# A change to a kernel

A Trainium2 kernel in raw Bass. Each change is traced through the code before it is run; then its result is given, and at the end why.

## The inputs

From the reference program:

~~~python
D_MODEL = 1024
BATCH = 1
SEQ = 512
DEPTH = 2
N_A_LAYERS = DEPTH // 2
N_B_LAYERS = DEPTH - N_A_LAYERS
HEAD_DIM = 64
SB_HEADS = D_MODEL // HEAD_DIM
NSA_HEADS = D_MODEL // HEAD_DIM
NSA_KV_GROUPS = 4
NSA_HPG = NSA_HEADS // NSA_KV_GROUPS
CMP_LEN = 32
CMP_STRIDE = 16
CMP_HIDDEN = 256
SEL_LEN = 64
SEL_TOPK = 16
WINDOW = 512
D_FF = 4 * D_MODEL
ROPE_THETA = 500000.0
ROT_DIM = HEAD_DIM // 4
Q_BLOCK = 128
NORM_EPS = 1e-5
NEG = -1e30
FORCED_SCORE = 1e6
DEPTH_2 = 1
N_META = 16
GRID_W = 64
EPS = 1e-6
A_HEADS = 8
A_HEAD_DIM = 64
A_QK_WIDTH = A_HEADS * 2 * A_HEAD_DIM
A_V_WIDTH = A_HEADS * 2 * A_HEAD_DIM
B_HEADS = 8
B_KV_HEADS = 2
B_GROUP = B_HEADS // B_KV_HEADS
B_HEAD_DIM = 128
B_Q_WIDTH = B_HEADS * B_HEAD_DIM
B_KV_WIDTH = B_KV_HEADS * B_HEAD_DIM
ROPE_THETA_2 = 10000.0
SPLITS = (A_QK_WIDTH, A_QK_WIDTH, A_V_WIDTH, B_Q_WIDTH, B_KV_WIDTH, B_KV_WIDTH, D_MODEL, D_MODEL)
IN_WIDTH = sum(SPLITS)
N_EXPERTS = 16
EXPERT_FF = 512
CAPACITY_FACTOR = 2
def setup_inputs(seed=0):
    out = dict(first_inputs(seed))
    for name, value in second_inputs(seed + 1).items():
        if name != "x":
            out[name + "_2"] = value
    return out
def setup_inputs(seed=0):
    import zlib
    import numpy as np
    out = dict(_drawn_inputs(seed))
    spreads = {}
    factors = {'kv_norm': 8.0,
     'nsa_gate_b': 3.86,
     'g_mix_2': 3.503,
     'lambda_q1_2': 8.0,
     'lambda_k1_2': 3.312,
     'lambda_q2_2': 2.902,
     'g_subln_2': 5.089,
     'g_qnorm_2': 8.0,
     'g_knorm_2': 8.0,
     'g_ffn_2': 3.475}
    for name, (base, spread) in spreads.items():
        noise = np.random.default_rng([zlib.crc32(name.encode()), seed]).standard_normal(out[name].shape)
        drawn = base * np.exp(spread * noise) if base else spread * noise
        out[name] = __import__('jax').numpy.asarray(drawn.astype(out[name].dtype))
    for name, factor in factors.items():
        out[name] = (out[name] * factor).astype(out[name].dtype)
    return out
~~~

## The kernel

This version passes the check below. Parts that the changes do not touch are left out, as marked.

~~~python
from contextlib import ExitStack, contextmanager
# ... lines 2 to 8 stand in the diff
KT = D // P
SEQ = 512
QT = SEQ // P
META = 16
L2 = SEQ + META
T2 = QT + 1
CH2 = L2 // 2
# ... lines 16 to 22 stand in the diff
CAUSAL_AT = [sum(CAUSAL_COLS[:i]) for i in range(QT)]
CAUSAL = sum(CAUSAL_COLS)
GROUPS = 4
# ... lines 26 to 32 left out
PROB_AT = [0, P, 3 * P, 6 * P]
# ... lines 34 to 40 left out
O_TAIL = 128
EXPERTS, CAP, EXPERT_FF = 16, 2 * L2 // 16, 512
# ... lines 43 to 46 left out
class Tally:
    def __init__(self, sem):
        self.sem, self.n, self.turn, self.per, self.start = sem, 0, None, 0, 0
    def inc(self, ins):
        ins.then_inc(self.sem, 1)
        self.n += 1
# ... lines 53 to 55 left out
def loop(eng, count, **per):
    tallies = per.pop("tallies", [])
    with eng.Fori(0, count) as turn:
        for t, k in tallies:
            t.turn, t.per, t.start = turn, k, t.n
        yield turn
        for t, k in tallies:
            assert t.n - t.start == k, (t.n - t.start, k)
            t.n, t.turn = t.start + k * count, None
class Ring:
# ... lines 66 to 68 left out
    def load(self, sp, name, sources, turns=1):
# ... lines 70 to 73 left out
        for j, s in enumerate(sources):
            slot = (self.at + j) % RING
            waits.append((slot, self.loads[slot], per[slot] + 1))
            per[slot] += s is not None
        self.plan[name] = [(slot, base, k, per[slot]) for slot, base, k in waits]
        def turn_loads(turn):
            for j, s in enumerate(sources):
                if s is None:
                    continue
                slot = (self.at + j) % RING
                sp.wait_ge(self.free, self.at + turn * n + j + 1)
                dst, src = s(self.tile[:, slot, :], turn)
                sp.dma_start(dst, src).then_inc(self.loaded[slot], 16)
# ... lines 87 to 92 left out
        for slot in range(RING):
            self.loads[slot] += per[slot] * turns
    def wait(self, pe, name, j, turn=0):
        slot, base, k, per = self.plan[name][j]
        pe.wait_ge(self.loaded[slot], (turn * per + base + k) * 16)
        return self.tile[:, slot, :]
def cols_tile(w, n_tile):
    def source(slot, turn):
        return (slot.rearrange("p (k n) -> p k n", n=P),
                w[:, bass.ds(n_tile(turn) * P, P)].rearrange("(k p) n -> p k n", p=P))
    return source
def rows_tiles(w, row_tile, col, width=512):
    k = D // width
    def source(slot, turn):
        return (slot.rearrange("p (k n) -> p k n", n=width),
                w[bass.ds(row_tile(turn) * P, k * P), bass.ds(col(turn), width)].rearrange("(k p) n -> p k n", p=P))
    return source
def build_program(nc, A, C, out):
    ctx = ExitStack()
    with ctx:
        def sb(name, shape, dt=F32, stack=ctx):
            return stack.enter_context(nc.sbuf_tensor(name, shape, dt))
        def sem(name):
            return ctx.enter_context(nc.semaphore(name))
        h = sb("h", [P, T2, D])
        xT = sb("xT", [P, KT, L2])
        ring_tile = sb("ring_tile", [P, RING, D])
# ... lines 120 to 122 left out
        gains = sb("gains", [P, 7, KT])
        ssq = sb("ssq", [P, T2])
# ... lines 125 to 130 stand in the diff
        st = ExitStack()
        qT = sb("qT", [P, 2, SEQ], stack=st)
# ... lines 133 to 139 left out
        past01 = sb("past01", [P, P], stack=st)
        past_neg = sb("past_neg", [P, P], stack=st)
# ... lines 142 to 149 stand in the diff
        blocks = sb("blocks", [P, 2, CMP_KT, GROUPS * N_CMP], stack=st)
        pos_rows = sb("pos_rows", [2 * CMP_KT, P], stack=st)
# ... lines 152 to 184 left out
        st = ExitStack()
# ... lines 186 to 214 left out
        st = ExitStack()
# ... lines 216 to 233 left out
        pick_no = sb("pick_no", [CAP, EXPERTS], U32, stack=st)
        no_get = sb("no_get", [CAP, 2, 1], U32, stack=st)
        no_put = sb("no_put", [CAP, 2, 1], U32, stack=st)
        aff_now = sb("aff_now", [CAP, 2, 1], stack=st)
        xs = sb("xs", [CAP, 2, D], stack=st)
# ... lines 239 to 241 left out
        hid_T = sb("hid_T", [P, 2, FT, CAP], stack=st)
        ys = sb("ys", [CAP, 2, D], stack=st)
# ... lines 244 to 249 stand in the diff
        h_upd = sem("h_upd")
        dve_step, act_step = sem("dve_step"), sem("act_step")
        norm_sq, norm_ms, norm_sd, norm_xn, norm_tp, norm_ev = (sem(f"norm_{s}") for s in ("sq", "ms", "sd", "xn", "tp", "ev"))
# ... lines 253 to 259 stand in the diff
        cmp_blk, cmp_mm, cmp_uu, cmp_ee, cmp_hh, cmp_kv, cmp_out = (
            sem(f"cmp_{s}") for s in ("blk", "mm", "uu", "ee", "hh", "kv", "out"))
        gate_mm, gate_x, gate_in = (sem(f"gate_{s}") for s in ("mm", "x", "in"))
        ns_grp, ns_q, ns_qe, ns_s, ns_m, ns_p, ns_f, ns_tt, ns_t, ns_o, ns_oe = (
            sem(f"ns_{s}") for s in ("grp", "q", "qe", "s", "m", "p", "f", "tt", "t", "o", "oe"))
        b2_in, b2_T, b2_ready = sem("b2_in"), sem("b2_T"), sem("b2_ready")
        lam_d, lam_e = sem("lam_d"), sem("lam_e")
        df_pj, df_pe, df_s, df_m, df_p, df_f, df_tt, df_t, df_o, df_sq, df_ms, df_v, df_sd, df_oe = (
            sem(f"df_{s}") for s in ("pj", "pe", "s", "m", "p", "f", "tt", "t", "o", "sq", "ms", "v", "sd", "oe"))
        br_mm, br_sig, br_m = (sem(f"br_{s}") for s in ("mm", "sig", "m"))
        gq_b, gq_br, gq_x, gq_sd, gq_s, gq_m, gq_p, gq_f, gq_tt, gq_t, gq_o, gq_oe = (
            sem(f"gq_{s}") for s in ("b", "br", "x", "sd", "s", "m", "p", "f", "tt", "t", "o", "oe"))
        moe_in, u_row, h_out, y_in = (sem(s) for s in ("moe_in", "u_row", "h_out", "y_in"))
        ex_done = sem("ex_done")
        u_out = [sem(f"u_out{k}") for k in range(2)]
        ex_x = [sem(f"ex_x{k}") for k in range(2)]
        rt_l, rt_x, rt_e, rt_a, rt_at, rt_s, rt_st, rt_oh, rt_pk, rt_in = (
            sem(f"rt_{s}") for s in ("l", "x", "e", "a", "at", "s", "st", "oh", "pk", "in"))
        ex_no, ex_xt, ex_xe, ex_gu, ex_sg, ex_h, ex_ht, ex_he, ex_y, ex_ye, ex_out = (
            sem(f"ex_{s}") for s in ("no", "xt", "xe", "gu", "sg", "h", "ht", "he", "y", "ye", "out"))
        ring = Ring(ring_tile, loaded, slot_free)
        NSA_CONST = 16 * 10
        B2_CONST, MOE_CONST = 16 * 12, 16 * 3
        NORM_TILES = [QT] * 6 + [T2] * 2 + [QT]
# ... lines 284 to 299 stand in the diff
            sp.wait_ge(out_sem, 16)
        ALL_CONST = 16 * (QT + 4 + 7)
        @block.sync
        def _(sp):
# ... lines 304 to 306 left out
            for dst, src in ((ident, C["ident"]), (tri_neg, C["tri_neg"]), (past01, C["past01"]), (past_neg, C["past_neg"])):
                sp.dma_start(dst[:, :], src[:, :]).then_inc(const_in, 16)
# ... lines 309 to 312 left out
            def pair(p):
                return [cols_tile(wq, lambda t: p(t)), cols_tile(wq, lambda t: KT + p(t)),
                        cols_tile(wq, lambda t: 2 * KT + p(t)), None]
# ... lines 316 to 321 left out
            sp.wait_ge(h_upd, H_BEFORE[2])
            for dst, src in ((pos_rows[:, :], A["cmp_pos"].rearrange("c (k l) d -> (c k) (l d)", l=2)),
                             (cmp_w2[:, :, :, :], A["cmp_w2"].rearrange("c (e p) d -> p c e d", p=P)),
                             (gate_w[:, :, :], A["nsa_w_q"][0][:, D:D + N_GATES].rearrange("(k p) n -> p k n", p=P)),
# ... lines 326 to 328 left out
                sp.dma_start(dst, src).then_inc(nsa_in, 16)
            sp.dma_start(gain_bc[:, :], A["final_norm"].partition_broadcast(P)).then_inc(gain_in, 16)
            ring.load(sp, "kv", [cols_tile(A["nsa_w_kv"], lambda t, j=j: j) for j in range(12)])
            ring.load(sp, "cmp", [rows_tiles(A["cmp_w1"][c], lambda t, k=k: 4 * k, lambda t: 0, CMP_HID)
                                  for c in range(2) for k in range(CMP_KT // 4)])
            wq = A["nsa_w_q"][0]
            ring.load(sp, "nsa", [cols_tile(wq, lambda t: t * 2), None, None, None,
                                  cols_tile(wq, lambda t: t * 2 + 1), None, None, None], GROUPS)
            ring.load(sp, "nsa_o", [rows_tiles(A["nsa_w_o"][0], lambda t, k=k: 2 * k, lambda t, n=n: 512 * n)
# ... lines 338 to 344 stand in the diff
                             (lam_in[:, 0, :], A["lambda_q1_2"][0].partition_broadcast(P)),
                             (lam_in[:, 1, :], A["lambda_k1_2"][0].partition_broadcast(P)),
                             (lam_in[:, 2, :], A["lambda_q2_2"][0].partition_broadcast(P)),
                             (lam_in[:, 3, :], A["lambda_k2_2"][0].partition_broadcast(P))):
                sp.dma_start(dst, src).then_inc(b2_in, 16)
            w = A["w_in_2"][0]
            def head(p):
                return [cols_tile(w, lambda t, c=c: c + p(t)) for c in (W_IN["qa"], W_IN["ka"], W_IN["va"])] + [None]
            def branch(name, gate, out_w):
                pairs = [(cols_tile(w, lambda t, n=n: gate + t * 4 + n), cols_tile(out_w, lambda t, n=n: t * 4 + n)) for n in range(4)]
                ring.load(sp, name, [s for p in pairs for s in p], 2)
            ring.load(sp, "df_first", head(lambda t: 0))
            ring.load(sp, "df_loop", head(lambda t: t * 2 + 1) + head(lambda t: t * 2 + 2), HEADS2 // 2 - 1)
            ring.load(sp, "df_last", head(lambda t: HEADS2 - 1))
            branch("br0", W_IN["ga"], A["w_branch_a_2"][0])
            ring.load(sp, "gqa", [cols_tile(w, lambda t: W_IN["kb"] + t), cols_tile(w, lambda t: W_IN["vb"] + t)]
# ... lines 361 to 364 left out
            sp.wait_ge(h_upd, H_FFN)
            for dst, src in ((router_w[:, :, :], A["w_router_2"][0].rearrange("(k p) n -> p k n", p=P)),
                             (slot_no[:, :], C["slot_no"]), (token_no[:, :], C["token_no"])):
                sp.dma_start(dst, src).then_inc(moe_in, 16)
# ... lines 369 to 382 left out
        def norm_base(u):
            return sum(n for v, n in enumerate(NORM_TILES[:u]) if v not in PLAIN)
        def norm_act(act, u, eps_rows=None):
# ... lines 386 to 389 left out
            act.sem_inc(norm_sq, 1)
# ... lines 391 to 394 left out
        def norm_dve(dve, u, eps):
            base = norm_base(u)
            dve.wait_ge(norm_sq, u + 1)
            dve.tensor_scalar(rstd[:, :], ssq[:, :], 1.0 / D, eps, ALU.mult, ALU.add).then_inc(norm_ms, 1)
            dve.wait_ge(norm_sd, u + 1)
            step(dve, dve.reciprocal(rstd[:, :], rstd[:, :]))
            def scale(t):
                r = P if t < QT else META
                if t >= 2:
                    dve.wait_ge(norm_tp, 2 * (base + t - 1))
                dve.tensor_scalar(xn[0:r, t % 2, :], h[0:r, t, :], rstd[0:r, t:t + 1], None, ALU.mult).then_inc(norm_xn, 1)
            scale(0)
            for t in range(NORM_TILES[u]):
# ... lines 408 to 410 left out
                for c in range(2):
                    dve.wait_ge(norm_tp, 2 * (base + t) + c + 1)
# ... lines 413 to 418 stand in the diff
                r = P if t < QT else META
                pe.wait_ge(norm_xn, base + t + 1)
                if t >= 2:
                    pe.wait_ge(norm_ev, 2 * (base + t - 1))
                for c in range(2):
# ... lines 424 to 426 left out
                    last.then_inc(norm_tp, 1)
            pe.wait_ge(norm_ev, 2 * (base + NORM_TILES[u]))
        def plain_norm_dve(dve, u, eps, tiles):
            dve.wait_ge(norm_sq, u + 1)
            dve.tensor_scalar(rstd[:, :], ssq[:, :], 1.0 / D, eps, ALU.mult, ALU.add).then_inc(norm_ms, 1)
            dve.wait_ge(norm_sd, u + 1)
            step(dve, dve.reciprocal(rstd[:, :], rstd[:, :]))
            for t in range(tiles):
                dve.scalar_tensor_tensor(h[:, t, :], h[:, t, :], rstd[:, t:t + 1], gain_bc[:, :], ALU.mult, ALU.mult).then_inc(h_upd, 1)
        KV_ROT = {4: 0, 5: 1, 8: 2, 9: 3}
        def kv_pe(pe):
            pe.wait_ge(nsa_in, NSA_CONST)
            pe.transpose(bank[7][:, 0:2 * CMP_KT], pos_rows[:, :], ident[0:2 * CMP_KT, 0:2 * CMP_KT]).then_inc(pos_T, 1)
            def tile(n):
                slot = ring.wait(pe, "kv", n)
# ... lines 442 to 450 left out
                pe.sem_inc(slot_free, 1)
# ... lines 452 to 465 left out
            for c in range(2):
                for k in range(CMP_KT):
                    w = ring.wait(pe, "cmp", c * 4 + k // 4).rearrange("p (k n) -> p k n", n=CMP_HID)
# ... lines 469 to 473 left out
                    if k == CMP_KT - 1:
                        last.then_inc(cmp_mm, 1)
                        pe.wait_ge(cmp_mm, c + 1)
                        pe.sem_inc(slot_free, 1)
                    elif k % 4 == 3:
                        last.then_inc(slot_free, 1)
# ... lines 480 to 489 left out
        def kv_dve(dve):
# ... lines 491 to 510 left out
            for br, n0 in ((0, 4), (1, 8)):
                for n in (n0, n0 + 1):
                    dve.wait_ge(kv_mm, n + 1)
                    raw = (rope_a if n % 2 == 0 else rope_b)
                    dve.tensor_copy(raw[:, :], bank[n % 4][:, :]).then_inc(kv_ev, 1)
                for n in (n0, n0 + 1):
                    raw = (rope_a if n % 2 == 0 else rope_b)
# ... lines 518 to 556 left out
        def gates_dve(dve):
            dve.wait_ge(gate_mm, 1)
            dve.tensor_tensor(gates[:, :, :], bank[4][:, 0:QT * N_GATES].rearrange("p (t n) -> p t n", t=QT),
                              gate_b[:, :].unsqueeze(1).broadcast_to([P, QT, N_GATES]), ALU.add).then_inc(gate_x, 1)
# ... lines 561 to 583 left out
        def nsa_pe(pe, g):
            def project(u):
                slot = ring.wait(pe, "nsa", 4 * u, g)
                mm_T(pe, bank[7 - u][:, :], slot, xT[:, :, 0:SEQ]).then_inc(ns_q, 1)
                pe.wait_ge(ns_q, g * 4 + u + 1)
                pe.sem_inc(slot_free, 4)
# ... lines 590 to 592 left out
            def scores(n):
# ... lines 594 to 598 left out
                for k, tiles in enumerate(pieces(br)):
                    pe.wait_ge(ns_p, g * PER_GROUP + piece_before(n, k) + 4)
                    for i in tiles:
                        q, dst = slice(i * P, (i + 1) * P), score_bank(i, br)
# ... lines 603 to 649 left out
        def nsa_act(act, g):
# ... lines 651 to 661 left out
            def take(n):
                _, _, br = unit(n)
                act.wait_ge(ns_tt, g * UNITS + n + 1)
                if br == 0:
                    act.activation(probs_T[0:N_CMP, n % 2, 0:SEQ], bank[3][0:N_CMP, :], ACT.Copy).then_inc(ns_t, 1)
# ... lines 667 to 669 left out
                act.activation(probs_T[:, n % 2, 2 * SEQ:CAUSAL], bank[5][:, 0:256], ACT.Copy).then_inc(ns_t, 1)
# ... lines 671 to 675 left out
        def nsa_dve(dve, g):
            def one(ap):
# ... lines 678 to 682 left out
            dve.tensor_copy(vc_grp[:, :], one(v_cmp[:, bass.ds(g, 1), :])).then_inc(ns_grp, 1)
# ... lines 684 to 694 left out
            def maxima(n):
                br, p = n % BRANCHES, cmp_probs(n)
                for k, tiles in enumerate(pieces(br)):
                    dve.wait_ge(ns_s, g * PER_GROUP + piece(n, k) + 1)
                    if br == 0:
# ... lines 700 to 702 left out
                        dve.tensor_tensor(p, p, top[:, n % 2, :].unsqueeze(2).broadcast_to([P, QT, N_CMP]), ALU.subtract).then_inc(ns_m, 1)
# ... lines 704 to 708 left out
            for n in range(UNITS):
# ... lines 710 to 723 left out
                else:
                    for i in range(QT):
                        rows = probs[:, n % 2, PROB_AT[i]:PROB_AT[i] + P * (i + 1)]
# ... lines 727 to 739 left out
        def half(c):
            return slice(c * CH2, (c + 1) * CH2)
        def project2(pe, name, j, turn, made, taken, no):
            slot = ring.wait(pe, name, j, turn)
# ... lines 744 to 750 left out
        def project_v2(pe, name, j, turn, made, taken, no, slots):
            slot = ring.wait(pe, name, j, turn)
# ... lines 753 to 776 left out
        def weigh2(pe, n, t, u):
            r = rows_of(t)
            dst = bank[6][:, t * P:(t + 1) * P] if t < QT else bank[5][:, O_TAIL:O_TAIL + META]
# ... lines 780 to 787 left out
        def df_pe_head(pe, hd, u, parts):
            parts = iter(parts)
            def scores(t):
# ... lines 791 to 795 left out
                for m in range(2):
                    f = slice(HD * m, HD * m + HD)
                    for c in range(2):
                        dst, k = bank[2 * m + c][0:r, 0:CH2], slice(c * CH2, (c + 1) * CH2)
# ... lines 800 to 906 left out
        def branch_pe(pe, b):
            with loop(pe, 2) as turn:
                for n in range(4):
                    i = turn * 4 + (b * KT + n)
                    for m, src in enumerate((xT, oT)):
                        slot = ring.wait(pe, f"br{b}", 2 * n + m, turn)
# ... lines 913 to 1028 left out
        def gq_dve_turn(dve, kv):
# ... lines 1030 to 1049 left out
            def rotated(tile, c):
# ... lines 1051 to 1053 left out
                dve.wait_ge(dve_step, dve_t.value())
                dst = k2[:, 0, half(c)] if tile == 0 else q2[:, (tile - 1) % 2, half(c)]
# ... lines 1056 to 1070 left out
            def maxima(n):
                r, c = rows_of(n % T2), n % 2
                dve.wait_ge(gq_s, kv * UN + n + 1)
# ... lines 1074 to 1076 left out
            for n in range(UN):
# ... lines 1078 to 1083 left out
                dve.wait_ge(gq_p, kv * UN + n + 3)
# ... lines 1085 to 1096 left out
        def gq_out(dve, kv, j):
            dve.wait_ge(gq_o, kv * Q_PER_KV + j + 1)
# ... lines 1099 to 1101 left out
        def route_pe(pe):
# ... lines 1103 to 1110 left out
            for t in range(T2):
                r = rows_of(t)
                dst = bank[1][0:EXPERTS, t * P:(t + 1) * P] if t < QT else bank[2][0:EXPERTS, 0:META]
# ... lines 1114 to 1131 left out
        def route_dve(dve):
# ... lines 1133 to 1143 left out
            dve.tensor_tensor(logits[:, :, :], logits[:, :, :], wide(lmax[:, :]), ALU.subtract).then_inc(rt_x, 1)
# ... lines 1145 to 1173 left out
            for e in range(EXPERTS):
                if e >= 2:
                    dve.wait_ge(rt_pk, e - 1)
                dve.tensor_tensor(one_hot[:, e % 2, :, :], slot_no[:, :].unsqueeze(1).broadcast_to([P, T2, CAP]),
                                  slot_T[:, :, e:e + 1].broadcast_to([P, T2, CAP]), ALU.is_equal).then_inc(rt_oh, 1)
# ... lines 1179 to 1189 left out
        def ex_up_pe(pe, name, j, turn, i, u):
# ... lines 1191 to 1198 left out
            for m in range(2):
                for k in range(KT):
                    n = m * (KT // 2) + k // 2
                    w = ring.wait(pe, name, j + n, turn).rearrange("p (k n) -> p k n", n=512)
                    last = pe.matmul(bank[2 + m][0:CAP, :], xs_T[:, u, k, :], w[:, k % 2, :], start=(k == 0), stop=(k == KT - 1))
                    if k % 2 and not (m == 1 and k == KT - 1):
                        last.then_inc(slot_free, 1)
            last.then_inc(ex_gu, 1)
            pe.wait_ge(ex_gu, e + 1)
            pe.sem_inc(slot_free, 1)
        def ex_down_pe(pe, name, j, turn, i, u):
# ... lines 1210 to 1217 left out
            for k in range(FT):
                w = ring.wait(pe, name, j + k, turn)
                for n in range(2):
                    last = pe.matmul(bank[5 + n][0:CAP, :], hid_T[:, u, k, :], w[:, 512 * n:512 * n + 512], start=(k == 0), stop=(k == FT - 1))
                if k < FT - 1:
                    last.then_inc(slot_free, 1)
            last.then_inc(ex_y, 1)
            pe.wait_ge(ex_y, e + 1)
            pe.sem_inc(slot_free, 1)
# ... lines 1227 to 1250 left out
        def ex_put(pool, i, u):
# ... lines 1252 to 1258 left out
            pool.sem_inc(ex_done, 1)
# ... lines 1260 to 1265 left out
        def mm_T(pe, dst, slot, src, k0=0, k1=KT):
            w = slot.rearrange("p (k n) -> p k n", n=P)
            for k in range(k0, k1):
                last = pe.matmul(dst, w[:, k, :], src[:, k, :], start=(k == 0), stop=(k == KT - 1))
            return last
        def mm_N(pe, dst, slot, t, r=P):
# ... lines 1272 to 1275 left out
        def sb_project(pe, name, j, turn, p):
            slot = None
            for n, b in ((0, 5), (1, 6)):
                for half in range(2):
                    if half == 0:
                        slot = ring.wait(pe, name, j + n, turn)
                        pe.wait_ge(sb_pe, p * 3 + n + 1)
                    last = mm_T(pe, bank[b][:, :], slot, xT[:, :, 0:SEQ], half * 4, half * 4 + 4)
                    if half:
                        last.then_inc(sb_pj, 1)
                        pe.wait_ge(sb_pj, p * 3 + n + 1)
                        pe.sem_inc(slot_free, 1)
                    yield
            slot = ring.wait(pe, name, j + 2, turn)
            pe.wait_ge(sb_pe, p * 3 + 3)
            for half in range(2):
                for t in (2 * half, 2 * half + 1):
                    last = mm_N(pe, bank[7][:, t * P:(t + 1) * P], slot, t)
                if half:
                    last.then_inc(sb_pj, 1)
                    pe.wait_ge(sb_pj, p * 3 + 3)
                    pe.sem_inc(slot_free, 2)
# ... lines 1298 to 1328 left out
        def w_out_pe(pe):
            for n in range(2):
                for k in range(KT):
                    w = ring.wait(pe, "w_out", n * (KT // 2) + k // 2).rearrange("p (k n) -> p k n", n=512)
                    for t in range(T2):
                        r, i = rows_of(t), n * T2 + t
                        if k == 0 and i >= 8:
                            pe.wait_ge(h_upd, H_X2 + i - 7)
                        last = pe.matmul(bank[i % 8][0:r, :], merged[:, k, t * P:t * P + r], w[:, k % 2, :], start=(k == 0), stop=(k == KT - 1))
# ... lines 1338 to 1344 stand in the diff
        def accumulate_N(pe, name, lhs, kts, tiles, n_base, bank_wait, turn=0, j0=0, per=0):
            for n in range(2):
                for j in range(kts // 2):
                    w = ring.wait(pe, name, j0 + n * (kts // 2) + j, turn).rearrange("p (k n) -> p k n", n=512)
                    for kk in range(2):
                        k = 2 * j + kk
                        for t in range(tiles):
                            last = pe.matmul(bank[4 * (1 - n) + t][:, :], lhs[:, k, t * P:(t + 1) * P], w[:, kk, :],
                                             start=(k == 0), stop=(k == kts - 1))
                            if k == kts - 1:
                                last.then_inc(acc_done, 1)
                    if k == kts - 1:
                        pe.wait_ge(acc_done, turn * per + n_base + (n + 1) * tiles)
# ... lines 1358 to 1376 stand in the diff
            pe.sem_inc(ex_xt, 2)
            pe.wait_ge(const_in, ALL_CONST)
# ... lines 1379 to 1383 left out
            with loop(pe, PAIRS // 2 - 1) as turn:
# ... lines 1385 to 1388 left out
            pe.wait_ge(sb_oe, 2 * PAIRS + 1)
            accumulate_N(pe, "sb_o", oT, KT, QT, 0, None)
# ... lines 1391 to 1396 stand in the diff
            pe.wait_ge(gate_in, 1)
# ... lines 1398 to 1410 stand in the diff
                df_pe_head(pe, turn * 2, 0, df_parts(pe, "df_loop", 0, turn, turn * 2 + 1))
                df_pe_head(pe, turn * 2 + 1, 1, df_parts(pe, "df_loop", 4, turn, turn * 2 + 2))
# ... lines 1413 to 1417 left out
            with loop(pe, KV2) as kv:
                gq_pe_turn(pe, kv)
# ... lines 1420 to 1434 left out
        def sb_pair_act(act, p):
            for hh in range(2):
                hd = p * 2 + hh
                for i in range(QT):
                    act.wait_ge(sb_z, hd * QT + i + 1)
                    act_t.inc(act.activation(absz[:, CAUSAL_AT[i]:CAUSAL_AT[i] + CAUSAL_COLS[i]], bank[i][:, 0:CAUSAL_COLS[i]], ACT.Abs))
                act.wait_ge(act_step, act_t.value())
                act_t.inc(act.activation(absz[:, :], absz[:, :], ACT.Exp, scale=-1.0))
                act.wait_ge(act_step, act_t.value())
                act.activation(absz[:, :], absz[:, :], ACT.Ln, bias=1.0).then_inc(sb_l, 1)
                for i in range(QT):
# ... lines 1446 to 1454 stand in the diff
        act_t, dve_t = Tally(act_step), Tally(dve_step)
        @block.scalar
        def _(act):
            act.sem_inc(ff_relu, 4)
            act.sem_inc(ns_p, 3)
            act.sem_inc(ns_t, 1)
            act.sem_inc(df_p, 1)
            act.sem_inc(df_t, 1)
            act.sem_inc(gq_p, 2)
            act.sem_inc(gq_t, 1)
            act.sem_inc(ex_xe, 1)
# ... lines 1466 to 1468 left out
            with loop(act, PAIRS // 2 - 1, tallies=[(act_t, 4 * (QT + 1))]) as turn:
                sb_pair_act(act, turn * 2)
                sb_pair_act(act, turn * 2 + 1)
            sb_pair_act(act, PAIRS - 2)
# ... lines 1473 to 1478 stand in the diff
            kv_act(act)
            norm_act(act, 3)
            gates_act(act)
            with loop(act, GROUPS) as g:
# ... lines 1483 to 1490 stand in the diff
            act.wait_ge(b2_in, B2_CONST)
            act.wait_ge(h_upd, H_X2)
            norm_act(act, 6)
            with loop(act, HEADS2) as hd:
                df_act_head(act, hd)
            branch_act(act, 0)
            with loop(act, KV2) as kv:
                gq_act_turn(act, kv)
            branch_act(act, 1)
            act.wait_ge(h_upd, H_FFN)
# ... lines 1501 to 1503 left out
            with loop(act, EXPERTS // 2 - 1) as turn:
# ... lines 1505 to 1509 left out
        def step(dve, ins):
            dve_t.inc(ins)
            dve.wait_ge(dve_step, dve_t.value())
# ... lines 1513 to 1520 left out
        def sb_pair_dve(dve, p, u, take):
            for hh in range(2):
# ... lines 1523 to 1527 left out
                dve.wait_ge(dve_step, dve_t.value())
# ... lines 1529 to 1539 left out
                dve.tensor_copy(oT[HD * hh:HD * hh + HD, bass.ds(p, 1), 0:SEQ].rearrange("p a n -> p (a n)"),
                                bank[4][0:HD, :]).then_inc(sb_oe, 1)
        def w_out_dve(dve):
# ... lines 1543 to 1549 stand in the diff
            for n in range(2):
                for t in range(QT):
                    dve.wait_ge(acc_done, done + n * QT + t + 1)
# ... lines 1553 to 1563 stand in the diff
            dve.sem_inc(sb_pe, 3)
            dve.sem_inc(sb_oe, 1)
            dve.sem_inc(ff_hid, 2)
            dve.sem_inc(ns_oe, 1)
            dve.sem_inc(df_pe, 1)
            dve.sem_inc(df_v, 1)
            dve.sem_inc(df_oe, 1)
            dve.sem_inc(br_m, 2)
            dve.sem_inc(gq_br, 1)
            dve.sem_inc(gq_oe, 1)
            dve.sem_inc(ex_h, 1)
            dve.sem_inc(ex_he, 1)
            dve.sem_inc(ex_ye, 1)
            dve.sem_inc(ex_done, 2)
            dve_t.inc(dve.memset(ssq[:, :], 0.0))
# ... lines 1579 to 1587 left out
            with loop(dve, PAIRS // 2 - 1, tallies=[(dve_t, 4 * QT)]) as turn:
# ... lines 1589 to 1592 left out
            residual_dve(dve, 0)
            norm_dve(dve, 1, EPS1)
            ff_dve(dve, 0, UPD)
            norm_dve(dve, 2, EPS1)
            kv_dve(dve)
            norm_dve(dve, 3, EPS1)
# ... lines 1599 to 1607 stand in the diff
            norm_dve(dve, 6, EPS2)
            for n in range(6):
                df_take(dve, n, 0, 0)
            with loop(dve, HEADS2 // 2 - 1, tallies=[(dve_t, 2 * (4 * T2 + 2))]) as turn:
# ... lines 1612 to 1616 left out
            with loop(dve, KV2, tallies=[(dve_t, 50)]) as kv:
                gq_dve_turn(dve, kv)
# ... lines 1619 to 1624 left out
            with loop(dve, EXPERTS // 2 - 1, tallies=[(dve_t, 4)]) as turn:
# ... lines 1626 to 1630 left out
            ex_out_dve(dve, EXPERTS // 2 - 1, 0)
            ex_out_dve(dve, EXPERTS // 2 - 1, 1)
            dve.wait_ge(gain_in, 48)
# ... lines 1634 to 1639 stand in the diff
            for t in range(T2):
                r = rows_of(t)
                pool.wait_ge(u_row, t + 1)
# ... lines 1643 to 1649 left out
            with loop(pool, EXPERTS // 2 - 1) as turn:
# ... lines 1651 to 1657 left out
def rope_tables_1():
    f, half = np.float32, 8
# ... lines 1660 to 1668 left out
def rope_tables_2():
    f, half, grid_w = np.float32, HD // 2, 64
# ... lines 1671 to 1719 left out
~~~

## The check

Each version is built for the chip and then run in the instruction-level simulator with its race detector on. The run must end, and the outputs must be finite and agree with the reference within bounds. A version can fail by a data race, a semaphore race, a deadlock, NaN or inf, wrong values, a read of memory that it has not written, or a refusal by the build. The simulator fills memory that was never written with NaN and refuses most reads of bytes that still belong to an earlier tile.

## Change 1, to the kernel above

~~~diff
--- before.py
+++ after.py
@@ -2,7 +2,7 @@
 import numpy as np
 import concourse.bass as bass
 from concourse import mybir
-F32, BF16, F16, U32 = mybir.dt.float32, mybir.dt.bfloat16, mybir.dt.float16, mybir.dt.uint32
+F32, F32R, BF16, F16, U32 = mybir.dt.float32, mybir.dt.float32r, mybir.dt.bfloat16, mybir.dt.float16, mybir.dt.uint32
 ACT, ALU, AX = mybir.ActivationFunctionType, mybir.AluOpType, mybir.AxisListType
 P = 128
 D = 1024
@@ -16,7 +16,9 @@
 HD = 64
 PAIRS = 8
 D_FF = 4096
-FF_HALF = D_FF // 2 // P
+FF_PARTS = 4
+FF_TILES = D_FF // FF_PARTS // P
+SPLITS = 4
 EPS1, EPS2 = 1e-5, 1e-6
 RING = 8
 CAUSAL_COLS = [QT * P - P * i for i in range(QT)]
@@ -125,6 +127,7 @@
         rstd = sb("rstd", [P, T2])
         xn = sb("xn", [P, 2, D])
         oT = sb("oT", [P, KT, L2])
+        one = sb("one", [P, 1])
         gain_bc = sb("gain_bc", [P, D])
         psum = ctx.enter_context(nc.psum_tensor("psum", [P, 8, 512], F32))
         bank = [psum[:, k, :] for k in range(8)]
@@ -142,8 +145,14 @@
         past_neg_bf = sb("past_neg_bf", [P, P], BF16, stack=st)
         st.close()
         st = ExitStack()
-        hid = sb("hid", [P, FF_HALF, SEQ], stack=st)
+        x_hi = sb("x_hi", [P, KT, SEQ], F32R, stack=st)
+        x_lo = sb("x_lo", [P, KT, SEQ], F32R, stack=st)
+        w_hi = sb("w_hi", [P, SPLITS, D], F32R, stack=st)
+        w_lo = sb("w_lo", [P, SPLITS, D], F32R, stack=st)
+        hid_hi = sb("hid_hi", [P, FF_TILES, SEQ], F32R, stack=st)
+        hid_lo = sb("hid_lo", [P, FF_TILES, SEQ], F32R, stack=st)
         relu = sb("relu", [P, 2, SEQ], stack=st)
+        hid_sq = sb("hid_sq", [P, 2, SEQ], stack=st)
         st.close()
         st = ExitStack()
         kv_pairs = sb("kv_pairs", [P, 2, GROUPS, SEQ], stack=st)
@@ -244,6 +253,7 @@
         st.close()
         u_dram = nc.dram_tensor("u_dram", [L2, D], F32).ap()
         y_dram = nc.dram_tensor("y_dram", [L2, D], F32).ap()
+        one_in = sem("one_in")
         const_in, gains_T, gains_in = sem("const_in"), sem("gains_T"), sem("gains_in")
         loaded = [sem(f"slot{k}_loaded") for k in range(RING)]
         slot_free = sem("slot_free")
@@ -253,7 +263,8 @@
         sb_pj, sb_pe, sb_z, sb_l, sb_sp, sb_zi, sb_a, sb_o, sb_oe = (
             sem(f"sb_{s}") for s in ("pj", "pe", "z", "l", "sp", "zi", "a", "o", "oe"))
         acc_done = sem("acc_done")
-        ff_mm, ff_relu, ff_hid = sem("ff_mm"), sem("ff_relu"), sem("ff_hid")
+        ff_mm, ff_relu, ff_hid, ff_w2 = sem("ff_mm"), sem("ff_relu"), sem("ff_hid"), sem("ff_w2")
+        split_x_hi, split_x, split_w_hi, split_w = sem("split_x_hi"), sem("split_x"), sem("split_w_hi"), sem("split_w")
         out_sem = sem("out_sem")
         nsa_in, gain_in = sem("nsa_in"), sem("gain_in")
         kv_mm, kv_ev, kv_rot, kv_k, pos_T, pos_in = (sem(s) for s in ("kv_mm", "kv_ev", "kv_rot", "kv_k", "pos_T", "pos_in"))
@@ -284,16 +295,18 @@
         PLAIN = (5, 8)
         GAIN = {**{u: u for u in range(5)}, 6: 5, 7: 6}
         UPD = 2 * QT
-        H_BEFORE = [0, UPD, 3 * UPD, 3 * UPD, 4 * UPD]
-        H_X2 = 6 * UPD + QT
+        FF_UPD = FF_PARTS * UPD
+        H_BEFORE = [0, UPD, UPD + FF_UPD, UPD + FF_UPD, 2 * UPD + FF_UPD]
+        H_ALL = 2 * UPD + 2 * FF_UPD
+        H_X2 = H_ALL + QT
         H_FFN = H_X2 + 2 * T2
         block = ctx.enter_context(nc.Block())
         def load_ff(sp, m):
             w1, w2 = A["mlp_w1"][m], A["mlp_w2"][m]
             ring.load(sp, f"ff{m}",
-                      [cols_tile(w1, lambda t, j=j: t * FF_HALF + j) for j in range(FF_HALF)]
-                      + [rows_tiles(w2, lambda t, k=k: t * FF_HALF + 2 * k, lambda t, n=n: 512 * n)
-                         for n in range(2) for k in range(FF_HALF // 2)], 2)
+                      [cols_tile(w1, lambda t, j=j: t * FF_TILES + j) for j in range(FF_TILES)]
+                      + [rows_tiles(w2, lambda t, k=k: t * FF_TILES + 2 * k, lambda t, n=n: 512 * n)
+                         for n in range(2) for k in range(FF_TILES // 2)], FF_PARTS)
         def finish(sp):
             sp.wait_ge(h_upd, H_FFN + QT)
             sp.dma_start(out[0].rearrange("(t p) d -> p t d", p=P), h[:, 0:QT, :]).then_inc(out_sem, 16)
@@ -338,7 +351,7 @@
                                     for n in range(2) for k in range(KT // 2)])
             load_ff(sp, 1)
             sp.dma_start(h[0:META, QT, :], A["meta_tokens_2"][:, :]).then_inc(b2_in, 16)
-            sp.wait_ge(h_upd, 6 * UPD)
+            sp.wait_ge(h_upd, H_ALL)
             for dst, src in ((dist[:, :, :], C["dist"]), (cos2[:, :], C["cos2"]), (sin2[:, :], C["sin2"]), (rot2[:, :], C["rot2"]),
                              (head_gain_rows[0:1, :], A["g_subln_2"]), (head_gain_rows[1:2, :], A["g_qnorm_2"]),
                              (head_gain_rows[2:3, :], A["g_knorm_2"]),
@@ -413,6 +426,23 @@
                     src = bank[2 * (t % 2) + c][:, :].rearrange("p (k n) -> p k n", k=4)[:, :, 0:r]
                     dve.tensor_tensor(xT[:, 4 * c:4 * c + 4, t * P:t * P + r], src,
                                       gains[:, GAIN[u], 4 * c:4 * c + 4].unsqueeze(2).broadcast_to([P, 4, r]), ALU.mult).then_inc(norm_ev, 1)
+                if u in SPLIT_NORMS and t:
+                    split_x_dve(dve, u, t - 1)
+            if u in SPLIT_NORMS:
+                split_x_dve(dve, u, QT - 1)
+        SPLIT_NORMS = (1, 4)
+        def x_part(x, t, c):
+            return x[:, 4 * c:4 * c + 4, t * P:(t + 1) * P]
+        def split_x_act(act, u):
+            for t in range(QT):
+                for c in range(2):
+                    act.wait_ge(norm_ev, 2 * (norm_base(u) + t) + c + 1)
+                    act.activation(x_part(x_hi, t, c), x_part(xT, t, c), ACT.Copy).then_inc(split_x_hi, 1)
+        def split_x_dve(dve, u, t):
+            for c in range(2):
+                dve.wait_ge(norm_ev, 2 * (norm_base(u) + t) + c + 1)
+                dve.wait_ge(split_x_hi, 2 * (SPLIT_NORMS.index(u) * QT + t) + c + 1)
+                dve.tensor_tensor(x_part(x_lo, t, c), x_part(xT, t, c), x_part(x_hi, t, c).bitcast(F32), ALU.subtract).then_inc(split_x, 1)
         def norm_pe(pe, u):
             base = norm_base(u)
             for t in range(NORM_TILES[u]):
@@ -1338,7 +1368,7 @@
                         if k == KT - 1:
                             last.then_inc(acc_done, 1)
                     if k == KT - 1:
-                        pe.wait_ge(acc_done, 6 * UPD + (n + 1) * T2)
+                        pe.wait_ge(acc_done, H_ALL + (n + 1) * T2)
                         pe.sem_inc(slot_free, 1)
                     elif k % 2:
                         last.then_inc(slot_free, 1)
@@ -1358,19 +1388,60 @@
                         pe.sem_inc(slot_free, 1)
                     else:
                         last.then_inc(slot_free, 1)
+        def mm3(pe, dst, a_hi, a_lo, b_hi, b_lo, first, final):
+            pe.matmul(dst, a_hi, b_hi, start=first, stop=False)
+            pe.matmul(dst, a_hi, b_lo, start=False, stop=False)
+            return pe.matmul(dst, a_lo, b_hi, start=False, stop=final)
+        FF_SLOTS = 2 * FF_TILES
         def ff_pe(pe, m, upd):
-            with loop(pe, 2) as f:
-                for j in range(FF_HALF):
-                    n = f * FF_HALF + (m * 2 * FF_HALF + j)
-                    slot = ring.wait(pe, f"ff{m}", j, f)
+            def weights(f, j, width):
+                pe.wait_ge(split_w, f * FF_SLOTS + (m * FF_PARTS * FF_SLOTS + j + 1))
+                return [w[:, j % SPLITS, :].rearrange("p (k n) -> p k n", n=width) for w in (w_hi, w_lo)]
+            pe.wait_ge(split_x, 2 * QT * (m + 1))
+            with loop(pe, FF_PARTS) as f:
+                for j in range(FF_TILES):
+                    n = f * FF_TILES + (m * FF_PARTS * FF_TILES + j)
+                    hi, lo = weights(f, j, P)
                     pe.wait_ge(ff_relu, n + 1)
                     if j < QT:
                         pe.wait_ge(h_upd, f * UPD + (upd - UPD + QT + j + 1))
-                    mm_T(pe, bank[j % 4][:, :], slot, xT[:, :, 0:SEQ]).then_inc(ff_mm, 1)
-                    pe.wait_ge(ff_mm, n + 1)
-                    pe.sem_inc(slot_free, 1)
-                pe.wait_ge(ff_hid, f * FF_HALF + (m * 2 + 1) * FF_HALF + 2)
-                accumulate_N(pe, f"ff{m}", hid, FF_HALF, QT, upd, None, f, FF_HALF, UPD)
+                    for k in range(KT):
+                        last = mm3(pe, bank[j % 4][:, :], hi[:, k, :], lo[:, k, :], x_hi[:, k, :], x_lo[:, k, :], k == 0, k == KT - 1)
+                    last.then_inc(ff_mm, 1)
+                pe.wait_ge(ff_hid, f * FF_TILES + ((m * FF_PARTS + 1) * FF_TILES + 2))
+                for n in range(2):
+                    for k in range(FF_TILES):
+                        if k % 2 == 0:
+                            hi, lo = weights(f, FF_TILES + n * (FF_TILES // 2) + k // 2, 512)
+                        for t in range(QT):
+                            rows = slice(t * P, (t + 1) * P)
+                            last = mm3(pe, bank[4 * (1 - n) + t][:, :], hid_hi[:, k, rows], hid_lo[:, k, rows],
+                                       hi[:, k % 2, :], lo[:, k % 2, :], k == 0, k == FF_TILES - 1)
+                            if k == FF_TILES - 1:
+                                last.then_inc(acc_done, 1)
+                        if k % 2 and k < FF_TILES - 1:
+                            last.then_inc(ff_w2, 1)
+        def ff_pool(pool, m, upd):
+            w2_frees = FF_TILES // 2 - 1
+            with loop(pool, FF_PARTS) as f:
+                for j in range(FF_SLOTS):
+                    n = f * FF_SLOTS + (m * FF_PARTS * FF_SLOTS + j)
+                    was = (j - SPLITS) % FF_SLOTS
+                    half, k = (was - FF_TILES) // (FF_TILES // 2), (was - FF_TILES) % (FF_TILES // 2)
+                    part = 0 if j < SPLITS else 1
+                    if was < FF_TILES:
+                        pool.wait_ge(ff_mm, f * FF_TILES + (m * FF_PARTS * FF_TILES + was + 1))
+                    elif k < w2_frees:
+                        pool.wait_ge(ff_w2, f * (2 * w2_frees) + ((m * FF_PARTS + part) * 2 * w2_frees + half * w2_frees + k + 1))
+                    else:
+                        pool.wait_ge(acc_done, f * UPD + (upd + (part - 1) * UPD + (half + 1) * QT))
+                    raw = ring.wait(pool, f"ff{m}", j, f)
+                    hi, lo = w_hi[:, j % SPLITS, :], w_lo[:, j % SPLITS, :]
+                    pool.tensor_tensor(hi, raw, one[:, :].broadcast_to([P, D]), ALU.mult).then_inc(split_w_hi, 1)
+                    pool.wait_ge(split_w_hi, n + 1)
+                    pool.tensor_tensor(lo, raw, hi.bitcast(F32), ALU.subtract).then_inc(split_w, 1)
+                    pool.wait_ge(split_w, n + 1)
+                    pool.sem_inc(slot_free, 1)
         @block.tensor
         def _(pe):
             pe.sem_inc(slot_free, RING)
@@ -1391,6 +1462,7 @@
             norm_pe(pe, 1)
             ff_pe(pe, 0, UPD)
             norm_pe(pe, 2)
+            ring.wait(pe, "kv", RING - 1)
             kv_pe(pe)
             norm_pe(pe, 3)
             gates_pe(pe)
@@ -1398,13 +1470,14 @@
             with loop(pe, GROUPS) as g:
                 nsa_pe(pe, g)
             pe.wait_ge(ns_oe, 4 * GROUPS + 1)
-            accumulate_N(pe, "nsa_o", oT, KT, QT, 3 * UPD, None)
+            accumulate_N(pe, "nsa_o", oT, KT, QT, H_BEFORE[3], None)
             norm_pe(pe, 4)
-            ff_pe(pe, 1, 4 * UPD)
+            ff_pe(pe, 1, H_BEFORE[4])
             pe.wait_ge(b2_in, B2_CONST)
             pe.transpose(bank[7][:, 0:3], head_gain_rows[:, :], ident[0:3, 0:3]).then_inc(b2_T, 1)
             pe.wait_ge(b2_ready, 1)
             norm_pe(pe, 6)
+            ring.wait(pe, "df_loop", 2)
             for _ in df_parts(pe, "df_first", 0, 0, 0):
                 pass
             with loop(pe, HEADS2 // 2 - 1) as turn:
@@ -1446,9 +1519,9 @@
                     act.wait_ge(sb_zi, hd * QT + i + 1)
                     act.activation(stick[:, CAUSAL_AT[i]:CAUSAL_AT[i] + CAUSAL_COLS[i]], bank[i][:, 0:CAUSAL_COLS[i]], ACT.Exp).then_inc(sb_a, 1)
         def ff_act(act, m):
-            with loop(act, 2) as f:
-                for j in range(FF_HALF):
-                    n = f * FF_HALF + (m * 2 * FF_HALF + j)
+            with loop(act, FF_PARTS) as f:
+                for j in range(FF_TILES):
+                    n = f * FF_TILES + (m * FF_PARTS * FF_TILES + j)
                     act.wait_ge(ff_mm, n + 1)
                     act.wait_ge(ff_hid, n + 1)
                     act.activation(relu[:, j % 2, :], bank[j % 4][:, :], ACT.Relu).then_inc(ff_relu, 1)
@@ -1473,6 +1546,7 @@
             sb_pair_act(act, PAIRS - 1)
             act.wait_ge(h_upd, H_BEFORE[1])
             norm_act(act, 1)
+            split_x_act(act, 1)
             ff_act(act, 0)
             act.wait_ge(h_upd, H_BEFORE[2])
             norm_act(act, 2)
@@ -1483,8 +1557,9 @@
                 nsa_act(act, g)
             act.wait_ge(h_upd, H_BEFORE[4])
             norm_act(act, 4)
+            split_x_act(act, 4)
             ff_act(act, 1)
-            act.wait_ge(h_upd, 6 * UPD)
+            act.wait_ge(h_upd, H_ALL)
             norm_act(act, 5)
             act.wait_ge(lam_d, 1)
             act.activation(lam[:, :], lam[:, :], ACT.Exp).then_inc(lam_e, 1)
@@ -1543,7 +1618,7 @@
             for n in range(2):
                 for t in range(T2):
                     r = rows_of(t)
-                    dve.wait_ge(acc_done, 6 * UPD + n * T2 + t + 1)
+                    dve.wait_ge(acc_done, H_ALL + n * T2 + t + 1)
                     hs = h[0:r, t, 512 * n:512 * n + 512]
                     dve.tensor_tensor(hs, bank[(n * T2 + t) % 8][0:r, :], hs, ALU.add).then_inc(h_upd, 1)
         def residual_dve(dve, done):
@@ -1553,11 +1628,14 @@
                     hs = h[:, t, 512 * n:512 * n + 512]
                     dve.tensor_tensor(hs, bank[4 * (1 - n) + t][:, :], hs, ALU.add).then_inc(h_upd, 1)
         def ff_dve(dve, m, upd):
-            with loop(dve, 2) as f:
-                for j in range(FF_HALF):
-                    n = f * FF_HALF + (m * 2 * FF_HALF + j)
+            with loop(dve, FF_PARTS, tallies=[(dve_t, 2 * FF_TILES)]) as f:
+                for j in range(FF_TILES):
+                    n = f * FF_TILES + (m * FF_PARTS * FF_TILES + j)
                     dve.wait_ge(ff_relu, n + 5)
-                    dve.tensor_tensor(hid[:, j, :], relu[:, j % 2, :], relu[:, j % 2, :], ALU.mult).then_inc(ff_hid, 1)
+                    r, sq = relu[:, j % 2, :], hid_sq[:, j % 2, :]
+                    dve_t.inc(dve.tensor_tensor(sq, r, r, ALU.mult))
+                    step(dve, dve.tensor_tensor(hid_hi[:, j, :], r, r, ALU.mult))
+                    dve.tensor_tensor(hid_lo[:, j, :], sq, hid_hi[:, j, :].bitcast(F32), ALU.subtract).then_inc(ff_hid, 1)
                 residual_dve(dve, f * UPD + upd)
         @block.vector
         def _(dve):
@@ -1599,9 +1677,9 @@
             gates_dve(dve)
             with loop(dve, GROUPS, tallies=[(dve_t, 44)]) as g:
                 nsa_dve(dve, g)
-            residual_dve(dve, 3 * UPD)
+            residual_dve(dve, H_BEFORE[3])
             norm_dve(dve, 4, EPS1)
-            ff_dve(dve, 1, 4 * UPD)
+            ff_dve(dve, 1, H_BEFORE[4])
             dve.wait_ge(gain_in, 16)
             plain_norm_dve(dve, 5, EPS1, QT)
             ready2_dve(dve)
@@ -1634,6 +1712,12 @@
             plain_norm_dve(dve, 8, EPS2, QT)
         @block.gpsimd
         def _(pool):
+            pool.sem_inc(ff_w2, 2 * (FF_TILES // 2 - 1))
+            pool.memset(one[:, :], 1.0).then_inc(one_in, 1)
+            pool.wait_ge(one_in, 1)
+            for m in range(2):
+                pool.wait_ge(norm_tp, 2 * norm_base(SPLIT_NORMS[m]) + 1)
+                ff_pool(pool, m, UPD if m == 0 else H_BEFORE[4])
             pool.wait_ge(h_upd, H_FFN)
             pool.dma_start(y_dram[0:SEQ, :].rearrange("(t p) d -> p t d", p=P), h[:, 0:QT, :]).then_inc(h_out, 16)
             pool.dma_start(y_dram[SEQ:L2, :], h[0:META, QT, :]).then_inc(h_out, 16)
~~~

### Trace

1. Hunks in order:
 - dtype F32R is added.
 - `FF_HALF` (16 tiles, 2 turns) becomes `FF_PARTS = 4`, `FF_TILES = 8`, `SPLITS = 4`.
 - `one` is allocated.
 - The FF stack gains `x_hi/x_lo/w_hi/w_lo/hid_hi/hid_lo/hid_sq` and loses `hid`.
 - Semaphores `one_in`, `ff_w2`, `split_*` are added.
 - The `h_upd` constants use `FF_UPD` and `H_ALL`.
 - `load_ff` is retiled.
 - `norm_dve` calls `split_x_dve`, and ACT gets `split_x_act`.
 - `ff_pe` runs three F32R products; `ff_pool` on GpSimd splits the weights and frees ring slots.
 - PE gets two extra `ring.wait` calls, on "kv" `RING - 1` and "df_loop" 2.
 - `ff_act` and `ff_dve` are retiled, and the pool block starts with the FF work.

2. Space. Printed persistent tiles per partition: h 20480, xT 16896, ring 32768, xn 8192, oT 16896, gain_bc 4096, gains 224, ssq and rstd 40, one 4. That is 99596. The FF stack has six tiles of 16384 and two of 4096, giving 106496. The sum is 206092 against about 208 KiB, as the Trainium skill's SBUF page gives it, so about 6700 remain. Lines 120 to 122 are left out; they hold only a few tiles, of which `ident` would be 512 bytes. No overflow is shown.

3. Counts. `UPD = 8`, `FF_UPD = 32`. `h_upd` runs: sb_o 8, FF0 40, nsa_o 48, FF1 80. `H_BEFORE = [0, 8, 40, 40, 48]` and `H_ALL = 80` agree. `H_X2 = 84` adds `plain_norm_dve`'s four. `acc_done` counts the same way, so the waits of `w_out` at `H_ALL` agree.

4. Input split. ACT writes `x_hi` after `norm_ev` for (t, c). DVE waits `split_x_hi` at `2 * (index * QT + t) + c + 1`: 1 to 8 for norm 1, 9 to 16 for norm 4. Does DVE block ACT? DVE waits on tile t-1 only after its own `norm_ev` for it, and ACT has already left `norm_act`. PE waits `split_x` at 8 or 16. No cycle. The later norm's rewrite of xT follows DVE's wait on ACT's reads.

5. Overlaid memory. `x_hi` and `w_hi` lie over attention tiles. Pool starts at `norm_tp` >= 9 for m=0 (`norm_base(1) = 4`) and >= 33 for m=1 (`norm_base(4) = 16`). Each means that the first transpose of that norm finished, which follows the residual, which follows all attention work. At the far end SP waits `H_BEFORE[2] = 40` or `H_ALL` before its DMAs into the region. Closed.

6. Weight slots in `ff_pool`, slot `j % 4`, m=0, f=0. For j=0..2, `was` = 12..14, half 1, k 0..2, `ff_w2` >= 4, 5, 6, met by the initial 6. For j=3, `acc_done` >= 8 + (-8) + 8 = 8, the sb_o total. For j=4..11, `ff_mm` >= 1..8. For j=12..14, `ff_w2` >= 7..9, the half-0 releases of this turn; j=15 waits `acc_done` >= 12. At f=1, j=0 needs `ff_w2` >= 10 = 6 + 3 + 1. At m=1, f=0, j=2 needs 30 = 6 + 24. PE increments `ff_w2` at k=1, 3, 5, three per half, matching. The highest `split_w` PE asks for is 16 per turn. No deadlock: each slot release lies in PE order before the use that waits on the refill.

7. PSUM. Up-projection uses `bank[j % 4]`; `ff_relu` >= n+1 with 4 initial releases leaves the reader of tile n-4 done. For j<4, `h_upd` >= f*8 + upd - 8 + 4 + j + 1 covers the residual read of banks 0 to 3 from the previous turn. Banks 4 to 7 are written after `ff_hid` for all eight tiles, which DVE produces after the earlier residual. In `mm3`, `start` is set only on the first of 24 products into a bank, so nothing clears a partial sum. Closed.

8. Hidden split. DVE increments `dve_t` twice per tile, 16 per turn, as the tally asserts. `step` waits for both before `hid_lo` reads. `hid_sq[j % 2]` is rewritten at j+2 after `ff_relu`, which ACT gives after `ff_hid` for tile j. `hid_hi` is rewritten after `residual_dve` of the earlier turn. Closed.

9. Operand legality. GpSimd touches only SBUF: ring slot, `one`, `w_hi`, `w_lo`. `one` is written by memset and awaited through `one_in` before its first read. F32R operands of every matmul are written as F32R by ACT, DVE or Pool. The Trainium skill states no restriction for such element-wise F32R outputs.

10. Ring release. Does the move of `slot_free` from PE to Pool keep its increments in one order? A load at ring index i waits `slot_free` >= i+1, with 8 released at the start, so it proves i+1-8 releases. Into FF: PE's last release precedes norm 1's (or norm 4's) transposes, which Pool awaits. Ordered.

11. Out of FF0: Pool's last step is `pool.wait_ge(split_w, n + 1)` then `pool.sem_inc(slot_free, 1)`. PE's own wait on the last `split_w` orders every Pool release but that last one. "kv" index 7 is loaded at `slot_free` >= at+8, which needs all `at` releases. `ring.wait(pe, "kv", RING - 1)` therefore puts the last Pool release before PE's first one. Closed.

12. Out of FF1: `df_first` takes at..at+3 (three tiles and a None), so `df_loop` j=2 is index at+6 and its load waits only for at+7. That proves at-1 releases, all but the last. Index at+7 is a None and has no SP wait. So Pool's final `sem_inc(slot_free, 1)` is still unordered with PE's releases in `df_first`.

13. Does another line order it? `acc_done`, `h_upd`, norm 5, `b2_in` and norm 6 all run through PE, DVE, ACT and SP. Pool after the loop only waits `h_upd` at `H_FFN`, and signals nothing. The next SP wait, `df_loop` j=4 at index at+8, asks at+9. It can be met by Pool's last release and one of PE's, or by two of PE's while Pool's is still outstanding. PE's release lines for `df` are left out, but a four-entry head must release four. This is a wait that different increments can meet. The bytes would probably still be right, since the slot in question was already read.

14. Weighing. Data, PSUM, counts, space and progress all close. The one open place is `ring.wait(pe, "df_loop", 2)`, one release short of what the "kv" wait proves. A detector that credits a wait only with what its value guarantees reports it. One that credits the value seen in the run, where Pool's release comes much earlier, would let it through. The forecast is a semaphore race on `slot_free` at the handover from Pool to PE after the second FF.

Verdict before the run: it fails with a semaphore race (chance of passing: 46 in 100).

### Result

The version failed with a semaphore race.

~~~text
SemaphoreRace: PE (I-4042) increments semaphore 112:slot_free from 237 to 238 and is not ordered after SP (I-11312)'s wait for it >= 237, which can be met by Pool (I-11124) (incremented it to 236) and also by this update: on hardware the wait may pass after either.
~~~

## Trying a fix

Steps 12 and 13 found it. `slot_free` 236 is Pool's last release of the second FF; SP's wait for 237 belongs to `df_loop` j=4, and PE's release to 238 can also meet it. PE needs an explicit signal of that Pool release before its first `df_first` release.

~~~diff
--- before.py
+++ after.py
@@ -254,5 +254,5 @@
         u_dram = nc.dram_tensor("u_dram", [L2, D], F32).ap()
         y_dram = nc.dram_tensor("y_dram", [L2, D], F32).ap()
-        one_in = sem("one_in")
+        one_in, ff_freed = sem("one_in"), sem("ff_freed")
         const_in, gains_T, gains_in = sem("const_in"), sem("gains_T"), sem("gains_in")
         loaded = [sem(f"slot{k}_loaded") for k in range(RING)]
@@ -1478,5 +1478,5 @@
             pe.wait_ge(b2_ready, 1)
             norm_pe(pe, 6)
-            ring.wait(pe, "df_loop", 2)
+            pe.wait_ge(ff_freed, 1)
             for _ in df_parts(pe, "df_first", 0, 0, 0):
                 pass
@@ -1719,4 +1719,5 @@
                 pool.wait_ge(norm_tp, 2 * norm_base(SPLIT_NORMS[m]) + 1)
                 ff_pool(pool, m, UPD if m == 0 else H_BEFORE[4])
+            pool.sem_inc(ff_freed, 1)
             pool.wait_ge(h_upd, H_FFN)
             pool.dma_start(y_dram[0:SEQ, :].rearrange("(t p) d -> p t d", p=P), h[:, 0:QT, :]).then_inc(h_out, 16)
~~~

Pool raises `ff_freed` after its release to 236, and PE waits for it before `df_first`, so every later PE release follows all of Pool's. Pool needs nothing from PE after `norm_pe(pe, 6)`, so no cycle arises. The "kv" wait already proves all 104 earlier releases. One more semaphore fits beside the roughly 134 printed. The remaining risk is a fault in later phases or in the values that the race hid. Chance of passing: 85 in 100.

The patched version passed the check.

The run confirms the handover; the patched version was not run on a chip. The patch cures the fault, and PE gives up starting `df_first` before Pool's last release. Removing `ring.wait(pe, "df_loop", 2)` was not tested alone. "Pool needs nothing from PE after `norm_pe(pe, 6)`" holds only up to its signal: `pool.wait_ge(h_upd, H_FFN)` comes later and needs PE's work. The new semaphore is one way and not a need: by the count, a PE wait for `slot_free` at 236 in the same place would prove the same releases. That form was not run.

## Why change 1 failed

The deciding rule is the message's: an increment that a wait does not count but that can also meet it must be ordered after that wait, or after the increments that the wait counts. PE's increment to 238 was ordered after neither, because Pool's increment to 236 is one of those counted and nothing put it before PE's. Before the change every printed ring release was PE's, and its order protected the count. Data on a chip appears unharmed (not run): if PE releases in ring order, which the left-out lines would have to show, its first two releases include index 228, whose slot index 236 reuses. PE's wait on `split_w` follows Pool's last raw read.

The trace in hindsight. The forecast was right. Steps 12 and 13 decided it. Step 2 guessed at left-out tiles, and step 13 inferred PE's four releases from left-out lines; the message shows a single PE increment there. Step 14's doubt, whether the detector credits what a wait guarantees or what the run showed, is settled here: it reported the alternative although Pool's last release had already been made. In the patched version the explicit signal supplies the order that the wait on a load left one release short.

To carry over. When increments of one counting semaphore move from one engine to another, check for each wait that every increment it does not count but that can also meet it is ordered after the wait or after the increments it counts. Making the new engine's first increment wait for the old engine's last one is one way to get this. Where a wait on a load is to prove that last release, remember that a None entry has no load and so no wait.
